# A change to a kernel

A Trainium2 kernel in raw Bass. Each change is traced through the code before it is run; then its result is given, and at the end why.

## The inputs

From the reference program:

~~~python
D_MODEL = 2048
BATCH = 1
SEQ = 256
DEPTH = 1
CTX_LEN = 256
GRID_W = 64
EPS = 1e-6
N_MOD = 6
D_MIX = D_MODEL
HY_W = D_MIX // 2
HY_GROUPS = 8
HY_ORDER = 2
HY_PROJ = (HY_ORDER + 1) * HY_W
HY_CONV = 3
HY_POS_EMB = 33
HY_FILT_H = 64
HY_TARGET = 1e-2
HY_FAST = 0.3
HY_SLOW = 1.5
SSD_W = D_MIX - HY_W
SSD_HEADDIM = 64
SSD_HEADS = SSD_W // SSD_HEADDIM
SSD_GROUPS = 2
SSD_HPG = SSD_HEADS // SSD_GROUPS
SSD_STATE = 128
SSD_CONV = 3
SSD_CHUNK = 128
SSD_XBC = SSD_W + 2 * SSD_GROUPS * SSD_STATE
SSD_DT = 2 * SSD_HEADS
PROJ_W = HY_PROJ + SSD_XBC + SSD_DT + SSD_W
D_FF = 4 * D_MODEL
CHUNK = 64
D_MIX_2 = D_MODEL
D_CONV = D_MIX_2 // 2
D_SSM = D_MIX_2 - D_CONV
CONV_WIDTH = 31
SSM_GROUP = 16
SSM_GROUPS = D_SSM // SSM_GROUP
SSM_STATE = 64
N_MEM = 256
MEM_HEADS = 4
MEM_HEAD_DIM = D_MODEL // MEM_HEADS
PEER_HEADS = 8
PEER_KEYS = 128
PEER_EXPERTS = PEER_KEYS * PEER_KEYS
PEER_DKEY = 128
PEER_HALF = PEER_DKEY // 2
PEER_TOPK = 16
PEER_BLOCK = 128
F32 = jnp.float32
def setup_inputs(seed=0):
    out = dict(first_inputs(seed))
    for name, value in second_inputs(seed + 1).items():
        if name != "x":
            out[name + "_2"] = value
    return out
def setup_inputs(seed=0):
    import zlib
    import numpy as np
    out = dict(_drawn_inputs(seed))
    spreads = {}
    factors = {'ctx': 4.897,
     'c_ctx': 5.324,
     'hy_conv_b': 2.906,
     'hy_norm_w': 3.822,
     'ssd_conv_b': 5.938,
     'ssd_d': 5.463,
     'ssd_norm_w': 3.812,
     'conv_ln_b_2': 4.011,
     'ssm_lam_re_2': 64.0,
     'norm_mem_g_2': 8.0,
     'mem_norm_g_2': 6.605,
     'norm_ffn_g_2': 8.0,
     'peer_w_q_2': 3.109,
     'peer_keys_2': 3.09,
     'peer_u_2': 3.458,
     'peer_v_2': 3.113}
    for name, (base, spread) in spreads.items():
        noise = np.random.default_rng([zlib.crc32(name.encode()), seed]).standard_normal(out[name].shape)
        drawn = base * np.exp(spread * noise) if base else spread * noise
        out[name] = jnp.asarray(drawn.astype(out[name].dtype))
    for name, factor in factors.items():
        out[name] = (out[name] * factor).astype(out[name].dtype)
    return out
~~~

## The kernel

This version passes the check below. Parts that the changes do not touch are left out, as marked.

~~~python
import math
from contextlib import ExitStack
import numpy as np
import concourse.bass as bass
from concourse import mybir
F32 = mybir.dt.float32
F32R = mybir.dt.float32r
U32 = mybir.dt.uint32
ALU = mybir.AluOpType
ACT = mybir.ActivationFunctionType
AX_X = mybir.AxisListType.X
P = 128
T = 256
TT = T // P
D = 2048
KD = D // P
EPS = 1e-6
RING = 4
HALF = 8
SLOTS = 4
QUARTER = 4
NORM_BANK = 7
BANK = 512
HY = 1024
HT = HY // P
HY_TILES = 3 * HT
XBC_TILES = 12
Z_TILES = 8
GRID = 64
HEADS = 16
HEAD = 64
MLP_TILES = 64
EPS_COL, ZERO_COL, QUARTER_COL = 0, 1, 2
CONV31 = 31
PAIRS = 32
MEM_HEADS = 4
PEER_HEADS = 8
KEYS = 128
TOPK = 16
# ... lines 40 to 59 left out
    shape = list(v.shape)
    shape[axis] = n
    return v.broadcast_to(shape)
class Signal:
    def __init__(self, sem):
        self.sem, self.base = sem, 0
class Chain:
    def __init__(self, sem):
        self.sem, self.n, self.per, self.i = sem, 0, 0, None
    def step(self, eng, ins):
        ins.then_inc(self.sem, 1)
        self.n += 1
        eng.wait_ge(self.sem, self.n if self.i is None else self.i * self.per + self.n)
    def loop(self, i, per, start=None):
        self.n = self.n if start is None else start
        self.i, self.per, self.start = i, per, self.n
# ... lines 76 to 79 left out
class Core:
    def __init__(self, nc, ctx, dram):
# ... lines 82 to 84 left out
        self.hi = self.sb("weights_hi", [P, SLOTS, QUARTER, P], F32R)
        self.lo = self.sb("weights_lo", [P, SLOTS, QUARTER, P], F32R)
# ... lines 87 to 90 left out
        self.mod = self.sb("mod", [P, 6 * KD, 2])
        self.gain = self.sb("gain", [P, 3 * KD])
        self.x = self.sb("x", [P, KD, T])
# ... lines 94 to 102 stand in the diff
        self.dve = Chain(self.sem("vector_step"))
        self.act = Chain(self.sem("scalar_step"))
        self.pool = Chain(self.sem("gpsimd_step"))
        self.prm = {n: self.params[:, PARAM_AT[n]:PARAM_AT[n] + c] for n, c in PARAM_COLS.items()}
        self.cst = {n: self.consts[:, CONST_AT[n]:CONST_AT[n] + c] for n, c in CONST_COLS.items()}
        self.squares = self.consts[:, CONST_AT["tri_f"]:CONST_AT["tri_f"] + T]
    def sem(self, name):
        return self.ctx.enter_context(self.nc.semaphore(name))
    def block(self, w, n):
        return self.dram[w][n].rearrange("p (k m) -> p k m", k=HALF)
def stream(core, sp, w, count, next_w, first, base):
    rounds = count // RING
    if rounds > 1:
        with sp.Fori(0, rounds - 1) as i:
            for s in range(RING):
                sp.wait_ge(core.split, i * (2 * RING) + (base + 2 * s + 2))
                sp.dma_start(core.ring[:, s], core.block(w, i * RING + (first + RING + s))).then_inc(core.landed[s], 16)
    for s in range(RING):
        sp.wait_ge(core.split, base + 2 * (count - RING + s) + 2)
        if next_w is not None:
            sp.dma_start(core.ring[:, s], core.block(next_w[0], next_w[1] + s)).then_inc(core.landed[s], 16)
def make_hi(core, act, g, i, per, base):
    slot, at = g // 2 % RING, g % 2 * QUARTER
    if g % 2 == 0:
        act.wait_ge(core.landed[slot], i * (2 * per) + 16 * (base // 8 + g // 8 + 1))
    act.wait_ge(core.multiplied, i * per + (base + g + 1))
    act.activation(core.hi[:, g % SLOTS], core.ring[:, slot, at:at + QUARTER], ACT.Copy).then_inc(core.rounded, 1)
def make_lo(core, dve, g, i, per, base):
    slot, at = g // 2 % RING, g % 2 * QUARTER
    dve.wait_ge(core.rounded, i * per + (base + g + 1))
    dve.tensor_tensor(core.lo[:, g % SLOTS], core.ring[:, slot, at:at + QUARTER],
                      core.hi[:, g % SLOTS].bitcast(F32), ALU.subtract).then_inc(core.split, 1)
def begin(core, eng, make, per, base, begun, source=None, quarters=SLOTS):
# ... lines 136 to 141 left out
    per = unroll * quarters
# ... lines 143 to 156 left out
def add_squares(core, dve, n, scratch):
    x = core.x[:, n, :]
    core.dve.step(dve, dve.tensor_tensor(scratch, x, x, ALU.mult))
    core.dve.step(dve, dve.tensor_tensor(core.squares, core.squares, scratch, ALU.add))
def rms_stage(core, name, src, dst, tiles, gain, bias=None, squares=None, sum_result=False, store=None):
    nc, ps = core.nc, core.ps
    squared, summed, rooted, scaled = core.norm_signals
# ... lines 164 to 169 left out
        group = tiles // 4
# ... lines 171 to 222 left out
def start_stage(core, ctx_tile, const_loads, scratch, squares):
    nc, ps, dram = core.nc, core.ps, core.dram
    loaded, made, split_c, ready = (core.sem(n) for n in ("inputs_loaded", "silu_made", "silu_split", "silu_ready"))
    tables = core.sem("tables_loaded")
    blocks = 6 * D // BANK
    turned = core.sem("mod_turned")
    with ExitStack() as own:
# ... lines 230 to 232 left out
        rows = own.enter_context(nc.sbuf_tensor("mod_rows", [4, 2, BANK], F32))
        block = own.enter_context(nc.Block())
        mod_sums = ps[:, 4, 0:12 * KD].rearrange("p (n c) -> p n c", c=2)
        rounds = blocks // 2
# ... lines 237 to 243 left out
        def _(act):
            act.wait_ge(loaded, 16)
            act.activation(silu_c[:], core.prm["cond"].rearrange("p (k c) -> p k c", c=2), ACT.Silu).then_inc(made, 1)
            act.wait_ge(split_c, 1)
            act.wait_ge(made, 1)
            act.activation(c4[:, :, 0:2], silu_c[:], ACT.Copy).then_inc(made, 1)
# ... lines 250 to 253 left out
        def _(pool):
# ... lines 255 to 260 left out
            for j, src in enumerate((core.x, ctx_tile)):
                sum_tiles(core, pool, src[:], scratch[:, 0:KD, :], squares[:, j:j + 1, :])
# ... lines 263 to 269 stand in the diff
            core.dve.step(dve, dve.memset(zeros[:], 0.0))
            dve.tensor_copy(c4[:], zeros[:]).then_inc(split_c, 1)
            dve.wait_ge(made, 2)
# ... lines 273 to 279 stand in the diff
            dve.wait_ge(turned, blocks)
            core.dve.step(dve, dve.tensor_tensor(core.mod[:], mod_sums, spread(core.prm["b_ada"], 2, 2), ALU.add))
            for n, (norm, part, who) in enumerate((("norm1", 1, 0), ("norm1", 1, 1), ("norm2", 4, 0))):
                dve.scalar_tensor_tensor(core.gain[:, n * KD:(n + 1) * KD], core.mod[:, part * KD:(part + 1) * KD, who],
                                         1.0, core.prm[norm], ALU.add, ALU.mult)
        @block.tensor
        def _(pe):
            def multiply(i, b, ks):
                for k in ks:
                    pe.wait_ge(core.split, i * (2 * KD) + (b * KD + k + 1))
                    for m, w in enumerate((core.hi, core.lo)):
                        mm = pe.matmul(ps[:, b % 2, :], c4[:, k, :], w[:, k % SLOTS].rearrange("p k m -> p (k m)"),
# ... lines 292 to 298 stand in the diff
                mm.then_inc(turned, 1)
            first, rest = range(KD // 2), range(KD // 2, KD)
# ... lines 301 to 308 left out
            multiply(rounds - 1, 1, first)
            turn(rounds - 1, 0)
# ... lines 311 to 333 stand in the diff
class Layer:
    def __init__(self, w, tiles, rhs, into=None, shape=None, finish=None, first=0, quarters=4, source=None, steps=0,
                 squares=False, norm=None):
        self.squares, self.norm = squares, norm
        self.w, self.tiles, self.rhs, self.into, self.shape, self.finish = w, tiles, rhs, into, shape, finish
        self.first, self.quarters, self.source, self.steps = first, quarters, source, steps
        self.unroll = 2 * SLOTS // quarters
        self.rounds, self.per = tiles // self.unroll, 2 * SLOTS
def sum_tiles(core, pool, src, scratch, out):
    step = lambda ins: core.pool.step(pool, ins)
    step(pool.tensor_tensor(scratch, src, src, ALU.mult))
    half = KD // 2
# ... lines 346 to 349 left out
def linear_stage(core, name, layers, next_w, loads=(), begin_next=True, squares_of=None):
    nc, ps = core.nc, core.ps
    loaded = core.sem(f"{name}_loaded") if loads else None
    squares = any(layer.squares for layer in layers)
    norm = layers[0].norm
# ... lines 355 to 365 stand in the diff
        sums = own.enter_context(nc.sbuf_tensor(f"{name}_sums", [P, 2, width, T], F32)) if width else None
# ... lines 367 to 376 stand in the diff
            for layer, after, start in zip(layers, layers[1:] + [None], starts[1:] + [None]):
                def follow(g):
                    if start is not None and g < after.quarters:
# ... lines 380 to 388 left out
        def _(sp):
            for tile, source in loads:
                sp.dma_start(tile, core.dram[source]).then_inc(loaded, 16)
# ... lines 392 to 402 left out
        def _(act):
            if norm is not None:
                total = ps[:, 1, 0:T]
                if norm.squares is not None:
                    total = ps[:, NORM_BANK, 0:T]
                    act.wait_ge(summed.sem, summed.base + 1)
                act.activation(std[:], total, ACT.Sqrt, bias=core.small[:, EPS_COL:EPS_COL + 1],
                               scale=1.0 / D).then_inc(rooted.sem, 1)
            def source_of(layer):
                def source(act, q):
                    act.wait_ge(core.multiplied, layer.Q + q + 1)
                    at = slice(q * QUARTER, (q + 1) * QUARTER)
                    if layer.norm is not None:
                        act.wait_ge(scaled.sem, scaled.base + (q + 1) * QUARTER)
                        if norm.bias is not None:
                            for t in range(q * QUARTER, (q + 1) * QUARTER):
                                ins = act.activation(layer.rhs[0][:, t, 0, :], layer.source[:, t, :], ACT.Identity,
                                                     bias=norm.bias[:, t:t + 1])
                            ins.then_inc(core.source_rounded, 1)
                            return
                    act.activation(layer.rhs[0][:, at, 0, :], layer.source[:, at, :], ACT.Copy).then_inc(core.source_rounded, 1)
# ... lines 424 to 436 stand in the diff
        def _(dve):
            if norm is not None:
                dve.wait_ge(rooted.sem, rooted.base + 1)
# ... lines 440 to 442 left out
            def source_of(layer):
                def scale(dve, q):
# ... lines 445 to 447 left out
                def source(dve, q):
# ... lines 449 to 453 left out
                    dve.wait_ge(core.source_rounded, layer.A + q + 1)
# ... lines 455 to 463 left out
                return source if layer.source is not None else None
            def take_of(layer):
                chained = core.dve.n
# ... lines 467 to 482 stand in the diff
            g = s * layer.quarters + q
            if layer.source is not None and s == 0:
                pe.wait_ge(core.source_split, layer.A + q + 1)
# ... lines 486 to 520 stand in the diff
            u = slot.rearrange("p (r t) -> p r t", t=g)
            y = dst[:, n, :].rearrange("p (r t) -> p r t", t=g)
            core.dve.step(dve, dve.scalar_tensor_tensor(
                y[:, :, 1:g], u[:, :, 0:g - 1], taps[:, bass.ds(n, 1)], y[:, :, 1:g], ALU.mult, ALU.add))
# ... lines 525 to 527 left out
    return Layer(w, tiles, rhs, shape=centre, finish=neighbours, first=first * 2, source=source, steps=len(rhs),
                 norm=norm)
def dt_stage(core, wdt, h_parts, ctx_parts, ssd, xbc, xbc_ctx):
    nc, ps = core.nc, core.ps
# ... lines 532 to 534 left out
    with ExitStack() as own:
# ... lines 536 to 540 left out
        rows = own.enter_context(nc.sbuf_tensor("dt_rows", [2 * H2, 2, 2, T], F32))
        with nc.Block() as block:
            @block.tensor
            def _(pe):
                pe.wait_ge(s["split"], 1)
                for j, src in enumerate((h_parts, ctx_parts)):
# ... lines 547 to 549 left out
                    mm.then_inc(s["products"], 1)
# ... lines 551 to 586 left out
                    dve.tensor_copy(rows[:, j], ps[0:2 * H2, 3 + j, :].rearrange("p (a t) -> p a t", a=2)).then_inc(s["rows"], 1)
# ... lines 588 to 614 left out
    step = lambda ins: core.dve.step(dve, ins)
# ... lines 616 to 623 left out
    nc, ps, dram = core.nc, core.ps, core.dram
# ... lines 625 to 632 left out
        h = sb("taps", [P, TT, 2, HY])
# ... lines 634 to 731 left out
    nc, ps = core.nc, core.ps
    per = {"turned": 4, "token": 4, "spectrum": 2, "product": 12, "result": 2}
    s = core.hyena_signals
    after = {n: o * c for n, c in per.items()}
# ... lines 736 to 801 left out
def ssd_state_stage(core, ssd, xbc, xbc_ctx):
    nc, ps = core.nc, core.ps
    F, B = 0, 1
# ... lines 805 to 882 left out
    nc, ps = core.nc, core.ps
# ... lines 884 to 980 left out
def mixer_norm_stage(core, z, y, h):
    nc, ps = core.nc, core.ps
    s = {n: core.sem(f"mixnorm_{n}") for n in ("squared", "summed", "rooted")}
    with ExitStack() as own:
        sb = lambda name, shape: own.enter_context(nc.sbuf_tensor(f"mn_{name}", shape, F32))
        sq, std = sb("sq", [P, 2 * HT, T]), sb("std", [P, HT + 2, T])
        with nc.Block() as block:
            @block.scalar
            def _(act):
                act.activation(sq[:, 0:HT, :], z[:, 0:HT, :], ACT.Square).then_inc(s["squared"], 1)
                act.activation(sq[:, HT:, :], y[:, 0:HT, :], ACT.Square).then_inc(s["squared"], 1)
                act.wait_ge(s["summed"], 1)
                eps = core.small[:, EPS_COL:EPS_COL + 1]
                act.activation(std[:, 0:HT, :].rearrange("p (b j) t -> p b (j t)", j=2), ps[:, 0:4, :], ACT.Sqrt,
                               bias=eps, scale=1.0 / P).then_inc(s["rooted"], 1)
                act.wait_ge(s["summed"], 2)
                act.activation(std[:, HT:, :], ps[:, 4:6, 0:T], ACT.Sqrt, bias=eps,
                               scale=2.0 / HY).then_inc(s["rooted"], 1)
            @block.tensor
            def _(pe):
# ... lines 1001 to 1004 left out
                mm.then_inc(s["summed"], 1)
# ... lines 1006 to 1010 left out
                mm.then_inc(s["summed"], 1)
            @block.vector
            def _(dve):
                for half, (at, src, gain) in enumerate(((slice(0, HT), z, "hy_norm"), (slice(HT, HT + 2), y, "ssd_norm"))):
                    dve.wait_ge(s["rooted"], half + 1)
                    core.dve.step(dve, dve.reciprocal(std[:, at, :], std[:, at, :]))
                    for t in range(HT):
                        r = std[:, t, :] if half == 0 else std[:, HT + t // 4, :]
# ... lines 1019 to 1030 stand in the diff
    class Ssd:
        pass
    with ExitStack() as mixer:
        sb = lambda name, shape, dt=F32: mixer.enter_context(nc.sbuf_tensor(name, shape, dt))
        u, xbc, zg = sb("u", [P, HY_TILES, T]), sb("xbc", [P, XBC_TILES, T]), sb("zg", [P, Z_TILES, T])
# ... lines 1036 to 1039 left out
        with ExitStack() as projections:
# ... lines 1041 to 1043 left out
            with nc.sbuf_tensor("context", [P, KD, T], F32) as ctx_tile:
                start_stage(core, ctx_tile, [(wdt[:], "w_dt")], u, xbc[:, 0:2, :])
                shift = core.mod[:, 0:KD, :]
                rms_stage(core, "norm_ctx", ctx_tile, ctx_tile, KD, core.gain[:, KD:2 * KD], shift[:, :, 1],
# ... lines 1048 to 1055 stand in the diff
                                Norm(core.x, core.gain[:, 0:KD], shift[:, :, 0], xbc[:, 0, :])),
                    conv3_layer(core, "w_mix", XBC_TILES, [h_parts, ctx_parts], HY_TILES, [xbc, xbc_ctx],
                                core.prm["ssd_conv_w"], core.prm["ssd_conv_b"], [GRID, T]),
                    Layer("w_mix", Z_TILES, [h_parts], shape=silu_z, first=2 * (HY_TILES + XBC_TILES)),
# ... lines 1060 to 1075 left out
        with ExitStack() as scan:
            sb2 = lambda name, shape: scan.enter_context(nc.sbuf_tensor(name, shape, F32))
            ssd.state = sb2("ssd_state", [P, 2, TT, HEADS, HEAD])
            ssd.xdt = sb2("ssd_xdt", [P, TT, 2, HEADS, HEAD])
            ssd_state_stage(core, ssd, xbc, xbc_ctx)
            ssd_scan_stage(core, ssd, xbc, zg)
# ... lines 1082 to 1104 stand in the diff
def s5_setup_stage(core, s5):
    nc, dram = core.nc, core.dram
    s = {n: core.sem(f"s5_{n}") for n in ("loaded", "c_loaded", "cleared", "dt", "rate", "exp", "bounded", "sine")}
    W = HT * 64
    with ExitStack() as own:
# ... lines 1110 to 1115 left out
        with nc.Block() as block:
            @block.sync
            def _(sp):
                sp.dma_start(rep[:], dram["s5_rep"]).then_inc(s["loaded"], 16)
                sp.wait_ge(s["cleared"], 1)
                for g in range(2):
                    for part in range(2):
                        sp.dma_start(s5.c[g * 64:(g + 1) * 64, part, :, g * 16:(g + 1) * 16],
                                     dram["s5_c"][part, g * 64:(g + 1) * 64]).then_inc(s["c_loaded"], 16)
# ... lines 1125 to 1181 left out
def local_mixers_stage(core, s5, proj, conv):
    nc, ps = core.nc, core.ps
# ... lines 1184 to 1186 left out
    with ExitStack() as own:
# ... lines 1188 to 1193 left out
        with nc.Block() as block:
# ... lines 1195 to 1273 left out
            def _(dve):
# ... lines 1275 to 1290 left out
                for n in range(PAIRS):
# ... lines 1292 to 1305 left out
                    for a, done in enumerate(("scan_r", "scan_i")):
                        dve.wait_ge(s["rotated"], 2 * n + a + 1)
                        dve.tensor_tensor_scan(v[:, n % 2, a, :], rate, bt[:, a, :], 0.0, ALU.mult,
                                               ALU.add).then_inc(s[done], 1)
# ... lines 1310 to 1317 left out
def glu_stage(core, y, parts, next_w):
    with core.nc.Block() as block:
        @block.scalar
        def _(act):
            act.activation(y, y, ACT.Gelu_apprx_tanh)
# ... lines 1323 to 1329 stand in the diff
    s = {n: core.sem(f"gn_{n}") for n in ("sums", "squared", "centred", "rooted", "scaled", "silu", "ssm_out", "conv_out")}
    width = HT * P
    with ExitStack() as own:
        sb = lambda name, shape: own.enter_context(nc.sbuf_tensor(f"gn_{name}", shape, F32))
        sq, std = sb("sq", [P, HT, T]), sb("std", [P, 3, T])
        with nc.Block() as block:
            @block.tensor
            def _(pe):
                def total(bank, src):
                    for t in range(HT):
                        mm = pe.matmul(ps[:, bank, 0:T], core.ones[:], src[:, t, :], start=t == 0, stop=t == HT - 1)
                    mm.then_inc(s["sums"], 1)
# ... lines 1342 to 1346 left out
            def _(act):
                eps = core.small[:, EPS_COL:EPS_COL + 1]
                def root(n):
                    act.wait_ge(s["sums"], n + 2)
                    act.activation(std[:, n, :], ps[:, n + 1, 0:T], ACT.Sqrt, bias=eps,
                                   scale=1.0 / width).then_inc(s["rooted"], 1)
# ... lines 1353 to 1357 left out
                for t in range(HT):
                    act.wait_ge(s["scaled"], t + 1)
                    act.activation(c[:, t, :], c[:, t, :], ACT.Silu, bias=core.prm["ln_b"][:, t:t + 1]).then_inc(s["silu"], 1)
# ... lines 1361 to 1364 left out
            def _(dve):
                dve.wait_ge(s["sums"], 1)
                dve.scalar_tensor_tensor(c, spread(ps[:, 0, 0:T], 1, HT), -1.0 / width, c, ALU.mult,
                                         ALU.add).then_inc(s["centred"], 1)
                for n, (src, dst, gain) in enumerate(((y, h[:, HT:, :], "grp_ssm"), (c, c, "ln_g"),
# ... lines 1370 to 1372 left out
                    for t in range(HT):
                        dve.scalar_tensor_tensor(dst[:, t, :], src[:, t, :], core.prm[gain][:, t:t + 1], std[:, n, :],
# ... lines 1375 to 1381 stand in the diff
        @block.sync
        def _(sp):
            stream(core, sp, "w_v", blocks * HALF, next_w, 0, Q)
        @block.scalar
        def _(act):
            begin(core, act, make_hi, 2 * KD, Q, core.begun)
            split_and_take(core, act, make_hi, lambda act, n, i, s: None, rounds, 2, KD, Q,
                           first_of_next(core, act, make_hi, Q + blocks * KD))
        @block.vector
# ... lines 1391 to 1397 stand in the diff
        @block.tensor
# ... lines 1399 to 1405 stand in the diff
                        for m in range(TT):
                            rows = slice(m * P, (m + 1) * P)
                            for j, (part, w) in enumerate(((0, hi), (0, lo), (1, hi))):
                                mm = pe.matmul(ps[:, 2 * b + m, :], mem[:, k, part, rows], w,
# ... lines 1410 to 1416 stand in the diff
    s = {n: core.sem(f"att_{n}") for n in ("scores", "max", "exp", "scaled", "turned", "probs", "out", "rounded", "taken")}
    units = [(h, t) for h in range(MEM_HEADS) for t in range(TT)]
    scale = 1.0 / math.sqrt(D // MEM_HEADS)
    with ExitStack() as own:
# ... lines 1421 to 1423 left out
        with nc.Block() as block:
            @block.tensor
            def _(pe):
# ... lines 1427 to 1436 left out
                for n in range(KD):
                    h = n // 4
                    pe.wait_ge(s["probs"], 8)
                    if n >= 8:
                        pe.wait_ge(s["taken"], n - 7)
# ... lines 1442 to 1473 left out
    nc, ps = core.nc, core.ps
# ... lines 1475 to 1482 left out
        half, halff = sb("half", [P, 2, TT, PEER_HEADS, TOPK], U32), sb("halff", [P, 2, TT, PEER_HEADS, TOPK])
# ... lines 1484 to 1562 left out
def gates_stage(core, turned, gates):
    nc, ps = core.nc, core.ps
    GROUP = 8
# ... lines 1566 to 1568 left out
    with nc.sbuf_tensor("gates_right", [P, GROUP, KEYS], F32) as right:
        rounds = T // GROUP
        with nc.Block() as block:
            @block.tensor
            def _(pe):
                pe.sem_inc(s["multiplied"], GROUP)
# ... lines 1575 to 1585 left out
            def _(act):
                def make_left(i, b):
                    n = 4 * (b % 2) + 3
                    act.wait_ge(s["multiplied"], i * GROUP + (4 * b + 4))
                    act.activation(left[:, n, :], keys, ACT.Abs, scale=-1.0,
                                   bias=turned[:, 0, bass.ds(i * GROUP + (4 * b + 3), 1)]).then_inc(s["left_abs"], 1)
                    act.wait_ge(s["left_abs"], i * 2 + (b + 1))
                    act.activation(left[:, n, :], left[:, n, :].bitcast(F32), ACT.Relu, scale=-1.0,
                                   bias=core.ones[:, 0:1]).then_inc(s["left_act"], 1)
                def store(i, b):
                    act.wait_ge(s["multiplied"], i * GROUP + (GROUP + 4 * b + 4))
                    act.activation(gates[:, :, bass.ds(i * GROUP + 4 * b, 4)].rearrange("p j t -> p t j"),
                                   ps[:, b, :].rearrange("p (t j) -> p t j", t=4), ACT.Copy).then_inc(s["stored"], 1)
                act.sem_inc(s["stored"], 2)
# ... lines 1600 to 1608 left out
            def _(dve):
                with dve.Fori(0, rounds) as i:
                    for b in range(2):
                        dve.wait_ge(s["multiplied"], i * GROUP + (4 * b + 3))
                        dve.tensor_tensor(left[:, 4 * b:4 * b + 3, :], spread(keys, 1, 3),
                                          spread(turned[:, 0, bass.ds(i * GROUP + 4 * b, 3)], 2, KEYS), ALU.is_equal)
                        for n in range(4 * b, 4 * b + 4):
                            at = bass.ds(i * GROUP + n, 1)
                            if n % 4 == 3:
                                dve.wait_ge(s["multiplied"], i * GROUP + (n + 1))
# ... lines 1619 to 1629 stand in the diff
    class S5:
        pass
    with ExitStack() as mixers:
        sb = lambda name, shape: mixers.enter_context(nc.sbuf_tensor(name, shape, F32))
        proj, conv = sb("proj", [P, 3 * HT, T]), sb("conv", [P, HT, T])
        with nc.sbuf_tensor("in2_parts", [P, KD, 2, T], F32R) as parts, nc.sbuf_tensor("h_in2", [P, KD, T], F32) as h:
            rows = lambda part: (lambda n: proj[:, n + part * HT, :])
# ... lines 1637 to 1644 stand in the diff
            sb2 = lambda name, shape: scans.enter_context(nc.sbuf_tensor(name, shape, F32))
            s5 = S5()
            s5.b, s5.c = sb2("s5_b", [P, HT, 2, 2, 64]), sb2("s5_cc", [P, 3, PAIRS, 32])
            s5.r, s5.turn = sb2("s5_r", [P, PAIRS]), sb2("s5_turn", [P, PAIRS])
            s5_setup_stage(core, s5)
            local_mixers_stage(core, s5, proj, conv)
        y = proj[:, 2 * HT:, :]
        with nc.sbuf_tensor("glu_parts", [P, HT, 2, T], F32R) as parts:
# ... lines 1653 to 1659 stand in the diff
        parts, h, mem = sb("att_parts", [P, KD, 2, T], F32R), sb("h_att", [P, KD, T]), sb("mem", [P, KD, T])
        mem_squares, mem_sum = sb("mem_squares", [P, KD, T]), sb("mem_sum", [P, 1, T])
        linear_stage(core, "mem_q", [Layer("w_q", KD, [parts], into=lambda n: q[:, n, :], source=h,
                                         norm=Norm(core.x, core.prm["norm_mem"], squares=core.squares))], ("w_k", 0),
                     loads=[(mem[:], "mem")], squares_of=(mem_squares[:], mem_sum[:]))
        linear_stage(core, "mem_k", [Layer("w_k", KD, [parts], into=lambda n: k[:, n, :], source=mem,
# ... lines 1666 to 1672 stand in the diff
            q, keys = sb("peer_q", [P, PEER_HEADS, T]), sb("peer_keys", [P, PEER_HEADS, KEYS])
            with nc.sbuf_tensor("h_ffn", [P, KD, T], F32) as h:
                linear_stage(core, "peer_q", [Layer("w_peer_q", PEER_HEADS, [parts], into=lambda n: q[:, n, :], source=h,
                                              norm=Norm(core.x, core.prm["norm_ffn"], squares=core.squares))],
                             ("w_u", 0), loads=[(keys[:], "peer_keys")], begin_next=False)
            top_experts_stage(core, q, keys, turned)
        with nc.sbuf_tensor("gates", [P, KEYS, T], F32) as gates:
            gates_stage(core, turned, gates)
# ... lines 1681 to 1691 stand in the diff
    d["mem"] = feature_major(a["mem_2"][0])
    d["w_in_2"] = blocks(a["w_in_2"][0])
    d["w_glu"] = blocks(a["ssm_glu_w_2"][0])
# ... lines 1695 to 1715 left out
        core = Core(nc, ctx, dram)
# ... lines 1717 to 1721 left out
    at = lambda n: slice(CONST_AT[n], CONST_AT[n] + CONST_COLS[n])
# ... lines 1723 to 1758 left out
def blocks(w, chunk=None):
    K, N = w.shape
# ... lines 1761 to 1764 left out
    N = w.shape[1]
# ... lines 1766 to 1782 left out
    rows = lambda v: np.broadcast_to(v.reshape(1, -1), (P, v.size))
# ... lines 1784 to 1820 left out
~~~

## The check

Each version is built for the chip and then run in the instruction-level simulator with its race detector on. The run must end, and the outputs must be finite and agree with the reference within bounds. A version can fail by a data race, a semaphore race, a deadlock, NaN or inf, wrong values, a read of memory that it has not written, or a refusal by the build. The simulator fills memory that was never written with NaN and refuses most reads of bytes that still belong to an earlier tile.

## Change 1, to the kernel above

~~~diff
--- before.py
+++ after.py
@@ -94,9 +94,10 @@
         self.ps = ctx.enter_context(nc.psum_tensor("ps", [P, 8, BANK], F32))
         self.landed = [self.sem(f"weights_landed{s}") for s in range(RING)]
         self.rounded, self.split, self.multiplied = (self.sem(f"weights_{n}") for n in ("rounded", "split", "multiplied"))
-        self.moved, self.summed, self.shaped = (self.sem(f"tile_{n}") for n in ("moved", "summed", "shaped"))
+        self.taken_act, self.taken_dve = self.sem("tile_taken_by_scalar"), self.sem("tile_taken_by_vector")
+        self.rounded_parts = self.sem("parts_rounded")
         self.source_rounded, self.source_split = self.sem("source_rounded"), self.sem("source_split")
-        self.quarters, self.tiles, self.moves, self.shapes, self.sources = 0, 0, 0, 0, 0
+        self.quarters, self.act_tiles, self.dve_tiles, self.groups, self.sources = 0, 0, 0, 0, 0
         self.begun = False
         self.norm_signals = [Signal(self.sem(f"norm_{n}")) for n in ("squared", "summed", "rooted", "scaled")]
         self.hyena_signals = {n: self.sem(f"hyena_{n}") for n in ("turned", "token", "spectrum", "product", "result")}
@@ -263,7 +264,8 @@
         @block.vector
         def _(dve):
             dve.sem_inc(core.multiplied, SLOTS)
-            dve.sem_inc(core.summed, 2)
+            dve.sem_inc(core.taken_act, 2)
+            dve.sem_inc(core.taken_dve, 2)
             dve.memset(core.ones[:], 1.0)
             for col, value in ((EPS_COL, EPS), (ZERO_COL, 0.0), (QUARTER_COL, 0.25)):
                 dve.memset(core.small[:, col:col + 1], value)
@@ -273,7 +275,7 @@
             dve.tensor_tensor(c4[:, :, 2:4], silu_c[:], c4[:, :, 0:2].bitcast(F32), ALU.subtract).then_inc(ready, 1)
             def take(dve, n, i, s):
                 dve.wait_ge(core.multiplied, i * (2 * KD) + (SLOTS + (s + 1) * KD))
-                dve.tensor_copy(rows[:, s], ps[0:4, s, :]).then_inc(core.summed, 1)
+                dve.tensor_copy(rows[:, s], ps[0:4, s, :]).then_inc(core.taken_dve, 1)
             begin(core, dve, make_lo, 2 * KD, 0, False)
             split_and_take(core, dve, make_lo, take, rounds, 2, KD, 0,
                            first_of_next(core, dve, make_lo, blocks * KD))
@@ -292,7 +294,7 @@
                                        start=(m, k) == (0, 0), stop=(m, k) == (1, KD - 1))
                     mm.then_inc(core.multiplied, 1)
             def turn(i, b):
-                pe.wait_ge(core.summed, i * 2 + (b + 3))
+                pe.wait_ge(core.taken_dve, i * 2 + (b + 3))
                 for j in range(BANK // P):
                     mm = pe.matmul(mod_sums[:, i * 8 + (b * 4 + j), :], rows[:, b % 2, j * P:(j + 1) * P],
                                    core.cst["halves"][0:4, :], start=True, stop=True)
@@ -311,23 +313,23 @@
             multiply(rounds - 1, 1, rest)
             turn(rounds - 1, 1)
     core.quarters += blocks * KD
-    core.tiles += blocks
+    core.dve_tiles += blocks
     core.begun = True
 def split_stage(core, src, dst, tiles):
     nc, group = core.nc, 4
-    base = core.shapes
+    base = core.groups
     with nc.Block() as block:
         @block.scalar
         def _(act):
             for t in range(0, tiles, group):
-                act.activation(dst[:, t:t + group, 0, :], src[:, t:t + group, :], ACT.Copy).then_inc(core.shaped, 1)
+                act.activation(dst[:, t:t + group, 0, :], src[:, t:t + group, :], ACT.Copy).then_inc(core.rounded_parts, 1)
         @block.vector
         def _(dve):
             for t in range(0, tiles, group):
-                dve.wait_ge(core.shaped, base + t // group + 1)
+                dve.wait_ge(core.rounded_parts, base + t // group + 1)
                 dve.tensor_tensor(dst[:, t:t + group, 1, :], src[:, t:t + group, :],
                                   dst[:, t:t + group, 0, :].bitcast(F32), ALU.subtract)
-    core.shapes += tiles // group
+    core.groups += tiles // group
 class Norm:
     def __init__(self, src, gain, bias=None, squares=None):
         self.src, self.gain, self.bias, self.squares = src, gain, bias, squares
@@ -355,11 +357,12 @@
     _, summed, rooted, scaled = core.norm_signals
     begun, begin_next = core.begun, begin_next and next_w is not None
     for layer in layers:
-        layer.Q, layer.N, layer.M, layer.S, layer.A = core.quarters, core.tiles, core.moves, core.shapes, core.sources
+        layer.by_act = layer.into is not None or layer.shape is not None
+        layer.taken = core.taken_act if layer.by_act else core.taken_dve
+        layer.Q, layer.N, layer.A = core.quarters, core.act_tiles if layer.by_act else core.dve_tiles, core.sources
         core.quarters += layer.tiles * layer.quarters
-        core.tiles += layer.tiles
-        core.moves += layer.tiles
-        core.shapes += layer.tiles if layer.shape is not None else 0
+        core.act_tiles += layer.tiles if layer.by_act else 0
+        core.dve_tiles += 0 if layer.by_act else layer.tiles
         core.sources += layer.quarters if layer.source is not None else 0
     with ExitStack() as own:
         width = max([len(layer.rhs) for layer in layers if layer.into is None], default=0)
@@ -367,10 +370,10 @@
         if norm is not None:
             std, rstd = (own.enter_context(nc.sbuf_tensor(f"{name}_{n}", [P, T], F32)) for n in ("std", "rstd"))
         block = own.enter_context(nc.Block())
-        def slots(layer, n, s):
-            if layer.into is not None:
-                return [layer.into(n)]
+        def slots(layer, s):
             return [sums[:, s % 2, j, :] for j in range(len(layer.rhs))]
+        def banks(layer, s):
+            return [ps[:, s % 2 + 2 * j, 0:T] for j in range(len(layer.rhs))]
         def run(eng, make, source_of, take_of):
             starts = [source_of(layer) for layer in layers]
             begin(core, eng, make, layers[0].per, layers[0].Q, begun, starts[0], layers[0].quarters)
@@ -424,13 +427,13 @@
                 return source if layer.source is not None else None
             def take_of(layer):
                 def take(act, n, i, s):
-                    act.wait_ge(core.multiplied, i * layer.per + (layer.Q + SLOTS + (s + 1) * layer.quarters))
-                    for j, slot in enumerate(slots(layer, n, s)):
-                        ins = act.activation(slot, ps[:, s % 2 + 2 * j, T:2 * T], ACT.Copy)
-                    ins.then_inc(core.moved, 1)
-                    if layer.shape is not None:
-                        act.wait_ge(core.summed, i * layer.unroll + (layer.N + s + 3))
-                        layer.shape(act, n, slots(layer, n, s)).then_inc(core.shaped, 1)
+                    if layer.by_act:
+                        act.wait_ge(core.multiplied, i * layer.per + (layer.Q + SLOTS + (s + 1) * layer.quarters))
+                        if layer.into is not None:
+                            ins = act.activation(layer.into(n), banks(layer, s)[0], ACT.Copy)
+                        else:
+                            ins = layer.shape(act, n, slots(layer, s), banks(layer, s))
+                        ins.then_inc(core.taken_act, 1)
                 return take
             run(act, make_hi, source_of, take_of)
         @block.vector
@@ -467,16 +470,16 @@
                 def take(dve, n, i, s):
                     if s == 0 and layer.steps:
                         core.dve.loop(i, layer.steps * layer.unroll, chained)
-                    dve.wait_ge(core.moved, i * layer.unroll + (layer.M + s + 1))
-                    for j, slot in enumerate(slots(layer, n, s)):
-                        ins = dve.tensor_tensor(slot, slot, ps[:, s % 2 + 2 * j, 0:T], ALU.add)
-                    ins.then_inc(core.summed, 1)
-                    if layer.shape is not None:
-                        dve.wait_ge(core.shaped, i * layer.unroll + (layer.S + s + 1))
+                    done = i * layer.unroll + (layer.N + s + 3)
+                    if not layer.by_act:
+                        def read(ins):
+                            ins.then_inc(core.taken_dve, 1)
+                            dve.wait_ge(core.taken_dve, done)
+                        dve.wait_ge(core.multiplied, i * layer.per + (layer.Q + SLOTS + (s + 1) * layer.quarters))
+                        layer.finish(dve, n, slots(layer, s)[0], banks(layer, s)[0], read)
                     elif layer.finish is not None:
-                        dve.wait_ge(core.summed, i * layer.unroll + (layer.N + s + 3))
-                    if layer.finish is not None:
-                        layer.finish(dve, n, slots(layer, n, s))
+                        dve.wait_ge(core.taken_act, done)
+                        layer.finish(dve, n, slots(layer, s))
                 return take
             run(dve, make_lo, source_of, take_of)
         def products(pe, layer, i, s, q):
@@ -486,35 +489,42 @@
             pe.wait_ge(core.split, i * layer.per + (layer.Q + g + 1))
             for k in range(QUARTER):
                 at, last = q * QUARTER + k, (q, k) == (layer.quarters - 1, QUARTER - 1)
-                for part in ((core.lo, core.hi) if last else (core.hi, core.lo)):
-                    for j, r in enumerate(layer.rhs):
-                        if part is core.hi:
-                            out, moving = ps[:, s % 2 + 2 * j, :], r[:, at].rearrange("p a t -> p (a t)")
-                        else:
-                            out, moving = ps[:, s % 2 + 2 * j, 0:T], r[:, at, 0, :]
-                        mm = pe.matmul(out, part[:, g % SLOTS, k, :], moving,
-                                       start=at == 0 and part is core.hi, stop=last and part is core.hi)
+                for part, half in ((core.hi, 0), (core.hi, 1), (core.lo, 0)):
+                    for out, r in zip(banks(layer, s), layer.rhs):
+                        mm = pe.matmul(out, part[:, g % SLOTS, k, :], r[:, at, half, :],
+                                       start=at == 0 and part is core.hi and half == 0, stop=last and part is core.lo)
             mm.then_inc(core.multiplied, 1)
         @block.tensor
         def _(pe):
             if norm is not None and norm.squares is not None:
                 pe.matmul(ps[:, NORM_BANK, 0:T], core.ones[:], norm.squares, start=True, stop=True).then_inc(summed.sem, 1)
-            for layer in layers:
-                with pe.Fori(0, layer.rounds) as i:
+            def tile(layer, i, s):
+                for q in range(layer.quarters):
+                    products(pe, layer, i, s, q)
+            for before, layer in zip([None] + layers, layers):
+                other = before is not None and before.by_act != layer.by_act
+                if other:
                     for s in range(layer.unroll):
-                        pe.wait_ge(core.summed, i * layer.unroll + (layer.N + s + 1))
-                        for q in range(layer.quarters):
-                            products(pe, layer, i, s, q)
+                        if s < 2:
+                            pe.wait_ge(before.taken, before.N + before.tiles + s + 1)
+                        else:
+                            pe.wait_ge(layer.taken, layer.N + s + 1)
+                        tile(layer, 0, s)
+                with pe.Fori(int(other), layer.rounds) as i:
+                    for s in range(layer.unroll):
+                        pe.wait_ge(layer.taken, i * layer.unroll + (layer.N + s + 1))
+                        tile(layer, i, s)
     core.begun = begin_next
     if norm is not None:
         summed.base += norm.squares is not None
         rooted.base += 1
         scaled.base += KD
 def conv3_layer(core, w, tiles, rhs, first, dests, taps, bias, rows, source=None, norm=None):
-    def centre(act, n, slots):
-        for dst, u in zip(dests, slots):
-            ins = act.activation(dst[:, n, :], u, ACT.Identity, bias=bias[:, bass.ds(n, 1)],
-                                 scale=taps[:, bass.ds(n + tiles, 1)])
+    def centre(act, n, slots, banks):
+        for dst, u, bank in zip(dests, slots, banks):
+            act.activation(dst[:, n, :], bank, ACT.Identity, bias=bias[:, bass.ds(n, 1)],
+                           scale=taps[:, bass.ds(n + tiles, 1)])
+            ins = act.activation(u, bank, ACT.Copy)
         return ins
     def neighbours(dve, n, slots):
         for dst, slot, g in zip(dests, slots, rows):
@@ -1019,12 +1029,11 @@
                         dve.scalar_tensor_tensor(h[:, half * HT + t, :], src[:, t, :],
                                                  core.prm[gain][:, t:t + 1], r, ALU.mult, ALU.mult)
 def gated(core, part, last=False):
-    def finish(dve, n, slots):
+    def finish(dve, n, slot, bank, read):
         at = bass.ds(n + part * KD, 1)
-        ins = dve.scalar_tensor_tensor(core.x[:, n, :], slots[0], core.mod[:, at, 0], core.x[:, n, :], ALU.mult, ALU.add)
+        read(dve.scalar_tensor_tensor(core.x[:, n, :], bank, core.mod[:, at, 0], core.x[:, n, :], ALU.mult, ALU.add))
         if last:
-            core.dve.step(dve, ins)
-            add_squares(core, dve, n, slots[0])
+            add_squares(core, dve, n, slot)
     return finish
 def first_block(core):
     nc = core.nc
@@ -1048,8 +1057,8 @@
                           xbc[:, 1, :])
                 split_stage(core, ctx_tile, ctx_parts, KD)
             with nc.sbuf_tensor("h_mix", [P, KD, T], F32) as h:
-                def silu_z(act, n, slots):
-                    return act.activation(zg[:, n, :], slots[0], ACT.Silu)
+                def silu_z(act, n, slots, banks):
+                    return act.activation(zg[:, n, :], banks[0], ACT.Silu)
                 linear_stage(core, "mix_in", [
                     conv3_layer(core, "w_mix", HY_TILES, [h_parts], 0, [u], core.prm["hy_conv_w"],
                                 core.prm["hy_conv_b"], [GRID], h,
@@ -1082,23 +1091,25 @@
         parts = sb("mix_parts", [P, KD, 2, T], F32R)
         h = sb("h_mixed", [P, KD, T])
         mixer_norm_stage(core, u, xbc, h)
-        linear_stage(core, "mix_out", [Layer("w_out", KD, [parts], finish=gated(core, 2, True), steps=3, squares=True, source=h)], ("w_mlp1", 0))
+        linear_stage(core, "mix_out", [Layer("w_out", KD, [parts], finish=gated(core, 2, True), steps=2, squares=True, source=h)], ("w_mlp1", 0))
     with nc.sbuf_tensor("mlp_parts", [P, KD, 2, T], F32R) as parts:
         with nc.sbuf_tensor("h_mlp", [P, KD, T], F32) as h:
             rms_stage(core, "norm_mlp", core.x, h, KD, core.gain[:, 2 * KD:3 * KD], core.mod[:, 3 * KD:4 * KD, 0],
                       core.squares)
             split_stage(core, h, parts, KD)
         with nc.sbuf_tensor("hidden", [P, MLP_TILES, 2, T], F32R) as hidden:
-            def squared_relu(dve, n, slots):
+            def relu(act, n, slots, banks):
+                return act.activation(slots[0], banks[0], ACT.Relu)
+            def square(dve, n, slots):
                 v, hi = slots[0], hidden[:, n, 0, :]
-                core.dve.step(dve, dve.scalar_tensor_tensor(v, v, 0.0, v, ALU.max, ALU.mult))
+                core.dve.step(dve, dve.tensor_tensor(v, v, v, ALU.mult))
                 core.dve.step(dve, dve.tensor_copy(hi, v))
                 dve.tensor_tensor(hidden[:, n, 1, :], v, hi.bitcast(F32), ALU.subtract)
             chunks = MLP_TILES // KD
             down = [Layer("w_mlp2", KD, [hidden[:, c * KD:(c + 1) * KD]], finish=gated(core, 5, c == chunks - 1),
-                          first=c * 2 * KD, squares=c == chunks - 1, steps=3 if c == chunks - 1 else 0)
+                          first=c * 2 * KD, squares=c == chunks - 1, steps=2 if c == chunks - 1 else 0)
                     for c in range(chunks)]
-            linear_stage(core, "mlp", [Layer("w_mlp1", MLP_TILES, [parts], finish=squared_relu, steps=2), *down],
+            linear_stage(core, "mlp", [Layer("w_mlp1", MLP_TILES, [parts], shape=relu, finish=square, steps=2), *down],
                          ("w_in_2", 0))
     rms_stage(core, "norm_first", core.x, core.x, KD, core.prm["final1"], squares=core.squares,
               sum_result=True)
@@ -1323,7 +1334,7 @@
     def gate(dve, n, slots):
         dve.tensor_tensor(y[:, n, :], y[:, n, :], slots[0], ALU.mult)
     linear_stage(core, "glu", [
-        Layer("w_glu", HT, [parts], shape=lambda act, n, slots: act.activation(slots[0], slots[0], ACT.Sigmoid),
+        Layer("w_glu", HT, [parts], shape=lambda act, n, slots, banks: act.activation(slots[0], banks[0], ACT.Sigmoid),
               finish=gate, quarters=2, source=y)], next_w)
 def group_norm_stage(core, c, y, h):
     nc, ps = core.nc, core.ps
@@ -1375,7 +1386,7 @@
                                                  ALU.mult, ALU.mult).then_inc(s[("ssm_out", "scaled", "conv_out")[n]], 1)
 def values_stage(core, mem, v, next_w):
     nc, ps = core.nc, core.ps
-    Q, N = core.quarters, core.tiles
+    Q, N = core.quarters, core.dve_tiles
     blocks = D // BANK
     rounds = blocks // 2
     with nc.Block() as block:
@@ -1391,7 +1402,7 @@
         def _(dve):
             def take(dve, n, i, s):
                 dve.wait_ge(core.multiplied, i * (2 * KD) + (Q + SLOTS + (s + 1) * KD))
-                dve.tensor_copy(v[:, :, n, :], ps[:, 2 * s:2 * s + 2, :]).then_inc(core.summed, 1)
+                dve.tensor_copy(v[:, :, n, :], ps[:, 2 * s:2 * s + 2, :]).then_inc(core.taken_dve, 1)
             begin(core, dve, make_lo, 2 * KD, Q, core.begun)
             split_and_take(core, dve, make_lo, take, rounds, 2, KD, Q,
                            first_of_next(core, dve, make_lo, Q + blocks * KD))
@@ -1399,7 +1410,7 @@
         def _(pe):
             with pe.Fori(0, rounds) as i:
                 for b in range(2):
-                    pe.wait_ge(core.summed, i * 2 + (N + b + 1))
+                    pe.wait_ge(core.taken_dve, i * 2 + (N + b + 1))
                     for k in range(KD):
                         pe.wait_ge(core.split, i * (2 * KD) + (Q + b * KD + k + 1))
                         hi, lo = (w[:, k % SLOTS].rearrange("p k m -> p (k m)") for w in (core.hi, core.lo))
@@ -1410,7 +1421,7 @@
                                                start=(j, k) == (0, 0), stop=(j, k) == (2, KD - 1))
                         mm.then_inc(core.multiplied, 1)
     core.quarters += blocks * KD
-    core.tiles += blocks
+    core.dve_tiles += blocks
     core.begun = True
 def attention_stage(core, q, k, v, out):
     nc, ps = core.nc, core.ps
@@ -1619,11 +1630,10 @@
                             dve.tensor_scalar(right[:, n, :], keys, turned[:, 1, at], turned[:, 2, at],
                                               ALU.is_equal, ALU.mult).then_inc(s["right"], 1)
 def onto_stream(core, last=True):
-    def finish(dve, n, slots):
-        ins = dve.tensor_tensor(core.x[:, n, :], core.x[:, n, :], slots[0], ALU.add)
+    def finish(dve, n, slot, bank, read):
+        read(dve.tensor_tensor(core.x[:, n, :], core.x[:, n, :], bank, ALU.add))
         if last:
-            core.dve.step(dve, ins)
-            add_squares(core, dve, n, slots[0])
+            add_squares(core, dve, n, slot)
     return finish
 def second_block(core, out):
     nc = core.nc
@@ -1637,8 +1647,7 @@
             linear_stage(core, "in2", [
                 Layer("w_in_2", HT, [parts], into=rows(0), source=h, norm=Norm(core.x, core.prm["norm_mix"])),
                 Layer("w_in_2", HT, [parts], first=2 * HT,
-                      shape=lambda act, n, slots: act.activation(slots[0], slots[0], ACT.Sigmoid),
-                      finish=lambda dve, n, slots: dve.tensor_copy(proj[:, n + HT, :], slots[0])),
+                      shape=lambda act, n, slots, banks: act.activation(proj[:, n + HT, :], banks[0], ACT.Sigmoid)),
                 Layer("w_in_2", HT, [parts], first=4 * HT, into=rows(2)),
             ], ("w_glu", 0))
         with ExitStack() as scans:
@@ -1653,7 +1662,7 @@
             glu_stage(core, y, parts, ("w_out_2", 0))
         with nc.sbuf_tensor("out2_parts", [P, KD, 2, T], F32R) as parts, nc.sbuf_tensor("h_out2", [P, KD, T], F32) as h:
             group_norm_stage(core, conv[:], y, h)
-            linear_stage(core, "mix2_out", [Layer("w_out_2", KD, [parts], finish=onto_stream(core), source=h, squares=True, steps=3)], ("w_q", 0))
+            linear_stage(core, "mix2_out", [Layer("w_out_2", KD, [parts], finish=onto_stream(core), source=h, squares=True, steps=2)], ("w_q", 0))
     with ExitStack() as attention:
         sb = lambda name, shape, dt=F32: attention.enter_context(nc.sbuf_tensor(name, shape, dt))
         q, k, v = sb("q", [P, KD, T]), sb("k", [P, KD, T]), sb("v", [P, TT, 4, BANK])
@@ -1666,7 +1675,7 @@
                                          norm=Norm(mem, core.prm["mem_norm"], squares=mem_sum[:, 0, :]))], ("w_v", 0))
         values_stage(core, parts, v, ("w_o", 0))
         attention_stage(core, q, k, v, parts)
-        linear_stage(core, "mem_out", [Layer("w_o", KD, [parts], finish=onto_stream(core), squares=True, steps=3)], ("w_peer_q", 0))
+        linear_stage(core, "mem_out", [Layer("w_o", KD, [parts], finish=onto_stream(core), squares=True, steps=2)], ("w_peer_q", 0))
     with nc.sbuf_tensor("expert_parts", [P, KD, 2, T], F32R) as parts, nc.sbuf_tensor("turned", [P, 3, T], F32) as turned:
         with ExitStack() as choice:
             sb = lambda name, shape: choice.enter_context(nc.sbuf_tensor(name, shape, F32))
@@ -1681,11 +1690,11 @@
             def gate_experts(dve, n, slots):
                 dve.tensor_tensor(gates[:, n, :], gates[:, n, :], slots[0], ALU.mult)
             up = Layer("w_u", KEYS, [parts], finish=gate_experts,
-                       shape=lambda act, n, slots: act.activation(slots[0], slots[0], ACT.Gelu_apprx_tanh))
+                       shape=lambda act, n, slots, banks: act.activation(slots[0], banks[0], ACT.Gelu_apprx_tanh))
             chunks = KEYS // KD
             down = [Layer("w_v_tab", KD, [parts], finish=onto_stream(core, c == chunks - 1), first=c * 2 * KD,
                           source=gates[:, c * KD:(c + 1) * KD, :], squares=c == chunks - 1,
-                          steps=3 if c == chunks - 1 else 0) for c in range(chunks)]
+                          steps=2 if c == chunks - 1 else 0) for c in range(chunks)]
             linear_stage(core, "experts", [up, *down], None)
     rms_stage(core, "norm_last", core.x, core.x, KD, core.prm["final2"], squares=core.squares, store=out)
 def second_layout(a, d):
~~~

### Trace

1. Hunks in order.
 - `Core`: `moved`, `summed`, `shaped` go; `taken_act`, `taken_dve`, `rounded_parts` and their counters arrive.
 - `start_stage`: both taken semaphores get 2; `take` and `turn` use `taken_dve`; `dve_tiles` grows by 24.
 - `split_stage`: `rounded_parts` with `groups`.
 - `linear_stage`: each layer is taken either by Scalar (`by_act`) or by Vector; `banks` gives `ps[:, s % 2 + 2j, 0:T]`; the second half-bank is no longer used.
 - Matmuls: three per k into one 256-column range. PE peels round 0 when the taker changes.
 - `conv3_layer.centre`: reads the bank twice and writes `dst` and `u`.
 - `gated`, `onto_stream`: read the bank directly; steps go from 3 to 2.
 - `relu`/`square`, the sigmoid, silu and gelu shapes, and `values_stage`: new signatures or semaphores.

2. Accumulation. For k at 0 the order is (hi,0) with start, (hi,1), (lo,0). At the last k, `stop=last and part is core.lo` marks the final product. With two rhs the banks are s%2 and s%2+2, each with one start. Output is 256 fp32, inside a 2 KiB bank. The three products hi·hi, hi·lo and lo·hi equal the old set. `mm` is the last matmul issued, and matmuls complete in program order, so the increment covers the tile.

3. Bank release on one counter. The initial value is 2, and after tile n of that counter it is n+3. Tile n waits for n+1, which is tile n-2 taken. In round i, `i*unroll + N + s + 1` gives this for first, middle and last trips.

4. Taker change, mlp: `before.tiles` = 64. Down tile 0 uses bank 0, last used by up tile 62, whose take sets N+65. The wait is N+64+0+1 = N+65. Down tile 1 waits N+66, tile 63's value. Unroll is 2, so `Fori(1, 8)` follows; at i=1, s=0 the wait is N+3 on `taken_dve`, the value after down tile 0. In experts, 128 up tiles give the same arithmetic. Deadlock is excluded there: Scalar's and Vector's takes do not wait on PE work later than the tile.

5. Vector take: `done` = N+s+3 (+ i*unroll), exactly the value after its own increment, so `add_squares` reads a finished `core.x[:, n]`. `add_squares` makes 2 steps, matching steps=2 and a period of 4. `square` makes two chained steps, matching steps=2. The scratch slot is in `sums`, since `into` is None there.

6. `start_stage`: the turn waits i*2+b+3 on `taken_dve`; block 0's copy sets 3. At i=11, b=1 the wait is 26 = 2+24. `values_stage` takes N from `dve_tiles` and increments the same semaphore. These agree.

7. Operands: one PSUM tensor input for each Vector op, Scalar reads PSUM fp32 and writes SBUF. These are legal. `in2`'s middle layer writes `proj[:, n + HT, :]` straight from the bank; its old `finish` copy is gone with no reader of the slot left.

8. Waits removed: Scalar's `act.wait_ge(core.summed, i * layer.unroll + (layer.N + s + 3))` before each shape. Question: did it also protect the two-entry `sums` slots? Scalar writes slot s%2 for tile n+2 while Vector's `finish` for tile n may still read it. Previously, Scalar's take of n+1 waited for Vector's sum of n+1, which Vector issued after `finish(n)`. That wait ordered the reuse. Now Scalar's take of n+2 waits only on `core.multiplied`.

9. Test with quarters=4 (mlp up, experts up, conv3). Four weight slots are one tile of lookahead. `make_lo` of tile n+2 needs `rounded` for it, hence `multiplied` of tile n+1's quarters. The body of `split_and_take` is left out; the offsets (`SLOTS` quarters in `begin`, take at Q+SLOTS+(s+1)*quarters) imply that work for quarter g+4 is made during quarter g, then the take. So Vector issues take(n) before `make_lo` of tile n+2. Scalar's take(n+2) needs multiplied(n+2), which needs that split. Vector is strict FIFO, and the split increment comes from a later instruction on it. The slot is therefore ordered here.

10. Test with `quarters=2`: only glu. Unroll is 4, per is 8, rounds 2; four quarters are two tiles of lookahead. Tiles 0 and 1 are made before the first turn. In tile 0's turn Vector makes quarters 4 and 5, which are tile 2, and then takes tile 0: waits `taken_act` ≥ N+3 and issues `gate`, reading `sums[:, 0, 0]`. So split for tile 2 precedes `gate(0)`.

11. Follow Scalar to tile 2. PE tile 2 waits `taken_act` ≥ N+3 (Scalar's own sigmoid of tile 0) and split of quarters 4 and 5, already given. Multiplied then reaches Q+4+6 = Q+10. Scalar's `make_hi` for quarters 8 and 9 needs multiplied Q+9 and Q+10, and the landing of ring slot 0, whose reload waits only for split of tile 0's two quarters. None waits on `gate(0)`. Scalar then runs the sigmoid of tile 2 into `slots[0]` = `sums[:, 0, 0]`.

12. Does another wait close it? Vector's quarters 6 and 7 come after `gate(0)`, but only tile 3 needs them; PE does tile 2 before tile 3, and Scalar's `make_hi` waits on multiplied, not split. Scalar's take(1) needs multiplied for quarters 2 and 3 only. In the old code take(1) waited on `summed` N+4, which follows `gate(0)` on Vector. No printed line replaces it. The same pair recurs for tiles 1 and 3, and on to 5 and 7. One reservation: an unseen `split_and_take` that took a tile before making the last quarters would close this.

13. Remaining: in `conv3_layer` `u` uses quarters 4 as in step 9, and the last Scalar copy carries the increment after both bank reads. `silu_z` and `in2` have no Vector finish.

14. Weighing. Counters, peeled round and accumulation agree. The unordered write-after-read on glu's `sums` slot exists irrespective of actual timing, so a detector based on ordering would be expected to report it. In time, `gate` would normally run long before, so values would likely be right. The forecast is a data race in the glu stage.

Verdict before the run: it fails with a data race (chance of passing: 30 in 100).

### Result

The version failed with a data race.

~~~text
RaceCondition: Single-core race (core 0)
WRITE(glu_sums) without proper synchronization with prior op READ(glu_sums) which is DVE instruction #2444, but this WRITE is only synchronized with DVE instructions through #2443.
Prior Instruction I-9679 : DVE TensorTensor wait:S[tile_taken_by_scalar]>=135 out=[dt.float32@proj_set+4096:[[6144, 128], [1, 256]]] in=[dt.float32@proj_set+4096:[[6144, 128], [1, 256]], dt.float32@glu_sums_set:[[512, 128], [1, 256]]] op=AluOpType.mult 
Current Instruction I-9625 : ACT Activation wait:S[weights_multiplied]>=1242 out=[dt.float32@glu_sums_set:[[512, 128], [1, 256]]] in=[dt.float32@ps_set:[[4096, 128], [1, 256]], 0, 1, 0] func=ActivationFunctionType.Sigmoid  update:S[tile_taken_by_scalar]++1
~~~

## Trying a fix

Steps 10 to 12 found it. ACT I-9625 is glu tile 2's Sigmoid (1242 = 1232+10), DVE I-9679 is `gate` of tile 0 (135 = 132+3), both on `sums[:, 0, 0]`. Repair: enough slots that reuse follows a split issued after `gate`; only glu exceeds two-tile unroll.

~~~diff
--- before.py
+++ after.py
@@ -367,10 +367,11 @@
     with ExitStack() as own:
         width = max([len(layer.rhs) for layer in layers if layer.into is None], default=0)
-        sums = own.enter_context(nc.sbuf_tensor(f"{name}_sums", [P, 2, width, T], F32)) if width else None
+        depth = max(layer.unroll for layer in layers)
+        sums = own.enter_context(nc.sbuf_tensor(f"{name}_sums", [P, depth, width, T], F32)) if width else None
         if norm is not None:
             std, rstd = (own.enter_context(nc.sbuf_tensor(f"{name}_{n}", [P, T], F32)) for n in ("std", "rstd"))
         block = own.enter_context(nc.Block())
         def slots(layer, s):
-            return [sums[:, s % 2, j, :] for j in range(len(layer.rhs))]
+            return [sums[:, s % depth, j, :] for j in range(len(layer.rhs))]
         def banks(layer, s):
             return [ps[:, s % 2 + 2 * j, 0:T] for j in range(len(layer.rhs))]
~~~

In glu, tile 4 now reuses tile 0's slot. Its products need splits of quarters 8 and 9, which Vector likely issues in tile 2's turn, after `gate` of tiles 0 and 1. No count changes. The slots grow by 2 KiB per partition in glu only, well below what `hidden` needs earlier. Stages after glu were never reached, so a hidden fault in attention or experts is the main risk. Chance of passing: 86 in 100.

The patched version passed the check.

The check passed, and no race was reported in the stages after glu; the patched version was not run on a chip. The patch cures the fault: it adds no wait, keeps Scalar reading the bank directly and gives up only SBUF space. The order of splits within a turn rested on the left-out body of `split_and_take`. No other printed layer passes `quarters=2`, so the code shows no other place to mend.

## Why change 1 failed

The deciding rule comes from the message: a write must be ordered after the prior read. Before the change, `act.wait_ge(core.summed, i * layer.unroll + (layer.N + s + 3))` gave that order.

The Trainium skill's architecture overview calls unsynced concurrent access a real hazard. On a chip (not run) the read waits on the count that frees bank 0, and the 24 matmuls of tile 2, which wait on the same count, come before the write, so actual harm is possible but unlikely.

The trace in hindsight. The forecast was right. Steps 8 and 10 to 12 decided it, and they hold: the removed wait, the two tiles of lookahead at `quarters=2`, and no other wait between the two accesses.

Steps 9 and 10 rested on the left-out body of `split_and_take`, inferred from the offsets. The reservation in step 12 is settled for this pair, since the write is ordered only up to the instruction before the read. The message does not name the recurrence on later tiles. The race-free reading of the `quarters=4` layers in step 9 agrees with the patched version, which leaves their two entries as they were.

To carry over. When a change removes a handshake between two engines, check every buffer it also protected, and compare each layer's weight lookahead in tiles with the number of buffer entries. A layer with fewer quarters per tile runs further ahead and can break a two-entry rotation that holds elsewhere.
